# A change to a kernel

A Trainium2 kernel in raw Bass. Each change is traced through the code before it is run; then its result is given, and at the end why.

## The inputs

From the reference program:

~~~python
D_MODEL = 1024
BATCH = 1
SEQ = 256
DEPTH = 2
N_META = 16
ATT_BLOCK = 128
ATT_HEADS = 16
ATT_HEAD_DIM = 64
DN_HEADS = 8
DN_HEAD_DIM = 128
DN_CONV = 4
DN_CHUNK = 64
FFN_DIM = 2816
FFN_CONV = 3
N_ATTN_LAYERS = (DEPTH + 1) // 2
N_DN_LAYERS = DEPTH // 2
ATT_HD = ATT_HEADS * ATT_HEAD_DIM
DN_HD = DN_HEADS * DN_HEAD_DIM
ATT_IN = 4 * ATT_HD + ATT_HEADS
DN_IN = 4 * DN_HD + 2 * DN_HEADS
EPS = 1e-6
NEG = -1e30
N_A = DEPTH // 2
N_B = DEPTH - N_A
H_A = 16
NOPE_A = 64
ROPE_A = 32
V_A = 64
Q_LORA = 768
KV_LORA = 256
WIDTH_A = H_A * V_A
QBLOCK = 128
H_B = 16
HD_B = 64
WIDTH_B = H_B * HD_B
MOBA_BLOCK = 256
MOBA_TOPK = 3
QCHUNK = 8
THETA = 10000.0
LN_EPS = 1e-5
RMS_EPS = 1e-6
ALPHA = (2 * DEPTH) ** 0.25
BETA = (8 * DEPTH) ** (-0.25)
_drawn_inputs = setup_inputs
def setup_inputs(seed=0):
    out = dict(first_inputs(seed))
    for name, value in second_inputs(seed + 1).items():
        if name != "x":
            out[name + "_2"] = value
    return out
def setup_inputs(seed=0):
    import zlib
    import numpy as np
    out = dict(_drawn_inputs(seed))
    spreads = {}
    factors = {'mla_q_norm_2': 8.0, 'mla_kv_norm_2': 8.0}
    for name, (base, spread) in spreads.items():
        noise = np.random.default_rng([zlib.crc32(name.encode()), seed]).standard_normal(out[name].shape)
        drawn = base * np.exp(spread * noise) if base else spread * noise
        out[name] = __import__('jax').numpy.asarray(drawn.astype(out[name].dtype))
    for name, factor in factors.items():
        out[name] = (out[name] * factor).astype(out[name].dtype)
    return out
~~~

## The kernel

This version passes the check below. Parts that the changes do not touch are left out, as marked.

~~~python
from contextlib import ExitStack
import numpy as np
import concourse.bass as bass
from concourse import mybir
F32 = mybir.dt.float32
F32R = mybir.dt.float32r
ALU = mybir.AluOpType
ACT = mybir.ActivationFunctionType
AX = mybir.AxisListType.X
P = 128
D = 1024
KT = D // P
META = 16
SEQ = 256
T = META + SEQ
# ... lines 16 to 19 left out
DNH = 8
C = 96
NC = 3
TP = C * NC
PAD = TP - T
# ... lines 25 to 91 left out
    at, where = 0, {}
# ... lines 93 to 101 left out
    at, where = 0, {}
# ... lines 103 to 116 left out
class Steps:
    def __init__(self, eng, sem):
        self.eng, self.sem, self.base, self.n = eng, sem, 0, 0
    def __call__(self, ins):
        ins.then_inc(self.sem, 1)
# ... lines 122 to 126 left out
        before = self.base + self.n
# ... lines 128 to 132 left out
def wait(eng, sem, value):
    if not isinstance(value, int) or value > 0:
        eng.wait_ge(sem, value)
def build(nc, x, table, params, w, out):
    tcol, tw = table_columns()
    pcol, pw = param_columns()
    unit0, at = {}, 0
# ... lines 140 to 143 left out
    with ctx:
        def sb(name, shape, rows=P):
            return ctx.enter_context(nc.sbuf_tensor(name, [rows, *shape], F32))
        def sem(name):
            return ctx.enter_context(nc.semaphore(name))
        banks = ctx.enter_context(nc.psum_tensor("banks", [P, 8, 512], F32))
        bank = [banks[:, i, :] for i in range(8)]
        ARENA = 73600
        X_AT, O_AT = ARENA, ARENA + 2 * 4 * KT * T
        SLAB = O_AT + 2 * 4 * KT * T
        slab_at = (nc.sbuf_base + 63) // 64 * 64
        ctx.enter_context(nc.sbuf_tensor("slab", [P, SLAB // 4 + 16], F32))
# ... lines 156 to 171 left out
        put_x, put_o = Place(X_AT, O_AT), Place(O_AT, SLAB)
        x_hi, x_lo = put_x("x_hi", [KT, T], dtype=F32R), put_x("x_lo", [KT, T], dtype=F32R)
# ... lines 174 to 198 left out
        act_step, dve_step, pool_step = sem("act_step"), sem("dve_step"), sem("pool_step")
# ... lines 200 to 204 left out
        put = Place(0, ARENA)
# ... lines 206 to 211 left out
        v_f = put("v_f", [T])
        gate, o_tmp = put("gate", [T]), put("o_tmp", [T])
        s_m = put("s_m", [2, 432])
        p_e = put("p_e", [2, 432])
        mx, rs, ri = put("mx", [2, 3]), put("rs", [2, 3]), put("ri", [2, 3])
        pt = put("pt", [2, 384])
        pt0 = put("pt0", [2, T], META)
        sp_a, sp_b, sp_c = (put(n, [T], 64) for n in ("sp_a", "sp_b", "sp_c"))
        rest = put.at
        SC = META + META + P + T
        rows_a = put("rows_a", [2, SC], P, F32R)
        c_2 = put("c_2", [SC])
        put.at = rest
        lat_op = put("lat_hi", [KT, T], dtype=F32R), put("lat_lo", [KT, T], dtype=F32R)
        kr_raw, kr_cos, kr_sin = (put(n, [SEQ]) for n in ("kr_raw", "kr_cos", "kr_sin"))
        q_copied, k_copied = sem("q_copied"), sem("k_copied")
        q_side, k_side = sem("q_side"), sem("k_side")
        qk_root = sem("qk_root")
        q_ready, k_ready, v_ready, gate_ready, th_ready = (sem(n) for n in (
            "q_ready", "k_ready", "v_ready", "gate_ready", "th_ready"))
        vf_ready, vt_done = sem("vf_ready"), sem("vt_done")
        o_ready, lat_ready, lat_hi_ready, lat_t = sem("o_ready"), sem("lat_ready"), sem("lat_hi_ready"), sem("lat_t")
        s_done, s_taken, max_ready, exp_done, p_ready = (sem(n) for n in (
            "s_done", "s_taken", "max_ready", "exp_done", "p_ready"))
        pt_done, pt_taken, o_done, o_taken = (sem(n) for n in ("pt_done", "pt_taken", "o_done", "o_taken"))
        small_done, rows_ready, kr_seen, kr_rot, kr_ready = (sem(n) for n in (
            "small_done", "rows_ready", "kr_seen", "kr_rot", "kr_ready"))
        ln_scaled = sem("ln_scaled")
        z_known, ln_done = sem("z_known"), sem("ln_done")
        put = Place(0, ARENA)
        hid_op = put("hid_hi", [FT, T], dtype=F32R), put("hid_lo", [FT, T], dtype=F32R)
        g_y, u_y, g_e, hid = (put(n, [2, T]) for n in ("g_y", "u_y", "g_e", "hid"))
        prod_ready, hid_hi_ready = sem("prod_ready"), sem("hid_hi_ready")
        tap_ready, conv_done, gelu_done, hid_ready = (sem(n) for n in (
            "tap_ready", "conv_done", "gelu_done", "hid_ready"))
        put = Place(0, ARENA)
        rows_d = put("rows_d", [DNH, TP], dtype=F32R)
        put.at = 0
        d_in = put("d_in", [DNH, TP], C)
        d_tr = put("d_tr", [DNH, TP], C)
        put.at -= 4 * DNH * TP
# ... lines 253 to 259 stand in the diff
        vb_all = put("vb_all", [DNH, NC, P], C)
        later_r = put("later_r", [TP], C, F32R)
        ident_r, gc_neg_r = put("ident_r", [C], C, F32R), put("gc_neg_r", [C], P, F32R)
        bg_two = put("bg_two", [TP])
        bg = put("bg", [TP])
        bg_t = put("bg_t", [NC, 64], C)
        eg_t, nbz = put("eg_t", [NC, DNH], C), put("nbz", [NC, DNH], C)
        g_last = put("g_last", [DNH, NC])
        put_o.at = O_AT
        kd_all = put_o("kd_all", [DNH, NC, P], C)
        g_pad = put_o("g_pad", [TP], 64)
        inv_at = put_o.at
        sd_a, sd_b, sd_c = (put_o(n, [T], 64) for n in ("sd_a", "sd_b", "sd_c"))
        put_o.at = inv_at
# ... lines 274 to 281 stand in the diff
        neg_a = sb("neg_a", [1], 64)
        o_raw = kn_all
        dn = {n: sem("dn_" + n) for n in (
            "tap", "conv", "sq", "ssq", "root", "inv", "gate", "bq", "bk", "row", "diff", "kn", "qn", "vt", "vt_out",
            "kk", "qq", "kt", "kt_out", "dec", "erow", "at", "qk", "qd", "raw", "negexp", "fixed", "two", "rows", "bg", "bgt",
            "pair", "clear", "x", "x_out", "dd", "d", "t", "d_in", "ks", "r", "u", "u_out", "o", "o_out", "s_up", "s_new",
            "osq", "osum", "oroot", "ohi", "olo", "oinv", "onorm", "ospread", "zero", "pads", "bgt_out", "eg", "ot")}
        block = ctx.enter_context(nc.Block())
        out_names = [n for n, kind, _ in STREAM if kind in ("out", "down")]
        out_stage = {n: i for i, n in enumerate(out_names)}
        def chunk(name, u, q):
            return u * 4 + (4 * unit0[name] + q)
        def chunk_width(name, q):
            return CHUNKS[KIND[name]][q]
        def split_hi(act, name, u, q):
            n, wd = chunk(name, u, q), chunk_width(name, q)
            act.wait_ge(loaded[q], u * 16 + 16 * (unit0[name] + 1))
            if unit0[name] or not isinstance(u, int) or u:
                act.wait_ge(chunk_used, n - 3)
            nc.scalar.activation(w_hi[:, q, 0:wd], raw[:, q, 0:wd], ACT.Copy).then_inc(hi_done, 1)
        def split_lo(dve, name, u, q):
            n, wd = chunk(name, u, q), chunk_width(name, q)
            dve.wait_ge(hi_done, n + 1)
            nc.vector.tensor_tensor(w_lo[:, q, 0:wd], raw[:, q, 0:wd], w_hi[:, q, 0:wd].bitcast(F32),
                                    ALU.subtract).then_inc(lo_done, 1)
        def following(name, u):
            if isinstance(u, int) and u == UNITS[name] - 1:
                return (NEXT[name], 0) if name in NEXT else None
            return name, u + 1
        def weights_here(pe, name, u, q):
            pe.wait_ge(lo_done, chunk(name, u, q) + 1)
        def product(dst, q, w0, src, k, cols, first, last, m_cols=P):
            c0, c1 = cols
            hi, lo = w_hi[:, q, w0:w0 + m_cols], w_lo[:, q, w0:w0 + m_cols]
            nc.tensor.matmul(dst, hi, src[0][:, k, c0:c1], start=first, stop=False)
            nc.tensor.matmul(dst, hi, src[1][:, k, c0:c1], start=False, stop=False)
            return nc.tensor.matmul(dst, lo, src[0][:, k, c0:c1], start=False, stop=last)
        @block.sync
        def _(sp):
            half = KT // 2
            sp.dma_start(h[:, 0:half], x[:, 0:half]).then_inc(tokens_in[0], 16)
            sp.dma_start(tab[:, 0:early], table[:, 0:early]).then_inc(s_in, 16)
# ... lines 324 to 365 left out
        def spread_of(cols):
            return banks[:, 4:8, SPREAD_AT:SPREAD_AT + width(cols)]
        def square(act, src, name, j, cols):
            n = sq0[name] + j
            wait(act, sq_used, n - SLOTS + 1)
# ... lines 371 to 384 left out
        def spread_pe(pe, name):
# ... lines 386 to 389 left out
            for g in range(GROUPS):
                r = slice(ROW * g, ROW * (g + 1))
                mm = nc.tensor.matmul(bank[4 + g][:, SPREAD_AT:SPREAD_AT + n_t], ones[r, :], src[r, 0:n_t], start=True, stop=True)
            mm.then_inc(spread_done, 1)
        def prime(act, name):
            n = PRIMES.index(name)
            wait(act, primed, n)
# ... lines 397 to 569 left out
        def out_act(act, wname, norm, cols):
            c0, c1 = cols
            split = out_splits(act, split_hi, wname)
            def tile(j, r):
# ... lines 574 to 579 left out
                wait(act, sq_used, n - 1)
# ... lines 581 to 668 left out
        def pe_project(pe, f, p, aw):
# ... lines 670 to 684 left out
            def queries():
                wait(pe, q_ready, g)
                feature("q", bank[0][:, 0:c1 - c0]).then_inc(chunk_used, 1)
            def keys():
                if f == 1:
                    feature("q1", bank[0][:, 256:512]).then_inc(chunk_used, 1)
                wait(pe, k_ready, g)
# ... lines 692 to 710 left out
            def values():
                wait(pe, v_ready, g)
# ... lines 713 to 717 left out
                for b, (b0, b1) in enumerate(blocks(f)):
                    dst = bank[2][:, b * P:(b + 1) * P]
                    for k in range(n):
                        hi, lo = (t_[:, t0 + k, b0:b0 + P] for t_ in op)
                        wk = slice(w0 + k * P, w0 + (k + 1) * P)
# ... lines 723 to 726 left out
            def gates(part=range(KT)):
                if 0 in part:
                    wait(pe, gate_ready, g)
# ... lines 730 to 742 left out
        def pe_scores(pe, f, p):
# ... lines 744 to 747 left out
            wait(pe, o_taken, g)
            wait(pe, pt_taken, 2 * g)
# ... lines 750 to 757 left out
            for b, ((q0, q1), (s0, s1)) in enumerate(part):
                for hh in range(2):
                    dst, n = bank[5 - hh][:, s0:s1], s1 - s0
                    r = slice(64 * hh, 64 * hh + 64)
# ... lines 762 to 786 left out
        def pe_outputs(pe, f, p):
# ... lines 788 to 790 left out
            if f == 0:
                part = [(slice(0, META), 0, (0, T), None), (slice(0, P), 1, (META, T), (0, 256)),
                        (slice(0, P), 2, (META + P, T), (256, 384))]
            else:
                part = [(slice(0, P), 0, (0, 256), (0, 256)), (slice(0, P), 1, (128, 256), (256, 384))]
# ... lines 796 to 851 left out
        def attention_act(act, st, f):
# ... lines 853 to 878 left out
            def roots(p):
                if f == 0:
                    g = p
                    act.wait_ge(q_side, g + 1)
                    wait(act, q_ready, g)
                    nc.scalar.activation(q_sq[:, 0:n], bank[0][:, 0:n], ACT.Sqrt, bias=eps["rms"], scale=1.0 / 64).then_inc(qk_root, 1)
                    act.wait_ge(k_side, g + 1)
                    wait(act, k_ready, g)
                    nc.scalar.activation(k_sq[:, 0:n], bank[1][:, 0:n], ACT.Sqrt, bias=eps["rms"], scale=1.0 / 64).then_inc(qk_root, 1)
            def exps(p):
                g = p + 8 * f
                for hh in range(2):
                    act.wait_ge(max_ready, 2 * g + hh + 1)
                    bl = list(enumerate(zip(blocks(f), s_cols(f))))
                    for b, ((q0, q1), (s0, s1)) in bl:
                        r = slice(0, q1 - q0)
                        ins = nc.scalar.activation(p_e[r, hh, s0:s1], s_m[r, hh, s0:s1], ACT.Exp, bias=mx[r, hh, b:b + 1],
                                                   scale=SCALE[f], accum_out=rs[r, hh, b:b + 1])
                        if b == len(bl) - 1:
                            ins.then_inc(exp_done, 1)
                        else:
                            st(ins)
# ... lines 901 to 915 left out
            def value_copy(p):
# ... lines 917 to 929 left out
                wait(act, gate_ready, g)
# ... lines 931 to 967 left out
        def attention_dve(dve, st, f):
# ... lines 969 to 972 left out
            def maxima(p):
# ... lines 974 to 976 left out
                for hh in range(2):
                    dve.wait_ge(s_done, 2 * g + hh + 1)
                    src = bank[5 - hh]
                    if f == 0:
                        r = slice(0, META)
# ... lines 982 to 988 left out
                    for b, ((q0, q1), (s0, s1)) in enumerate(zip(blocks(f), sc)):
                        r = slice(0, q1 - q0)
# ... lines 991 to 993 left out
            def norm(p, which):
# ... lines 995 to 1005 left out
                if which == "q":
                    wait(dve, k_ready, g)
# ... lines 1008 to 1017 left out
                src, rr = bank[bk][:, 0:n], slice(0, P)
# ... lines 1019 to 1034 left out
            def bias_rows(p):
                if f == 0:
                    st.settle()
                    for hh in range(2):
                        ins = nc.vector.tensor_scalar(rows_a[:, hh, :], c_2[:], tb("own_head_a")[:, bass.ds(p * 2 + hh, 1)], None,
                                                      ALU.mult)
                    ins.then_inc(rows_ready, 1)
            def probs(p):
                g = p + 8 * f
                for hh in range(2):
# ... lines 1045 to 1047 left out
                    for b, ((q0, q1), (s0, s1)) in enumerate(zip(blocks(f), sc)):
                        r = slice(0, q1 - q0)
                        ins = nc.vector.tensor_scalar(p_e[r, hh, s0:s1], p_e[r, hh, s0:s1], ri[r, hh, b:b + 1], None, ALU.mult)
                        if b == len(sc) - 1:
                            ins.then_inc(p_ready, 1)
            def outputs(p):
                g = p + 8 * f
                dve.wait_ge(o_done, g + 1)
                wait(dve, o_ready, g)
# ... lines 1057 to 1064 left out
            def gates(p):
                g = p + 8 * f
                dve.wait_ge(th_ready, g + 1)
                wait(dve, o_taken, g)
# ... lines 1069 to 1076 left out
            if f == 0:
                z, full = sp_c[0:16], slice(SC - T, SC)
# ... lines 1079 to 1186 left out
        def ffn_dve(dve, st, f):
            o0 = 0 if f == 0 else META
            def step(u, r):
# ... lines 1190 to 1192 left out
                for back in (1, 2):
                    lo = max(o0, back)
                    for half, y in ((0, g_y), (1, u_y)):
                        ins = nc.vector.scalar_tensor_tensor(y[:, r, lo:T], bank[2 * r + half][:, lo - back:T - back],
                                                             conv_w(f, j, half, 2 - back), y[:, r, lo:T], ALU.mult, ALU.add)
                        if back == 1:
                            st(ins)
                        elif half == 1:
                            ins.then_inc(conv_done, 1)
# ... lines 1202 to 1231 left out
        def dn_pe(pe):
# ... lines 1233 to 1235 left out
                for k in range(KT):
                    mm = product(dst[:, 0:T], which, k * P, x_op, k, (0, T), k == 0, k == KT - 1)
                mm.then_inc(chunk_used, 1)
            def head_sum(d, which):
                pos = d + 32 * which
                pe.wait_ge(dn["sq"], 2 * d + which + 1)
                nc.tensor.matmul(bank[7][0:ROWS, 0:T], tb("one_of")[:, ROWS - pos:2 * ROWS - pos], (q_sq, k_sq)[which][:, 0:T],
                                 start=d == 0 and which == 0, stop=d == DNH - 1 and which == 1).then_inc(dn["ssq"], 1)
            def project(d):
                for which in range(4):
                    if which == 3:
                        pe.wait_ge(dn["gate"], d) if d else pe.wait_ge(dn["raw"], 2)
                    elif d >= 2:
                        pe.wait_ge(dn["conv"], 3 * (d - 2) + which + 1)
                    feature(d, which)
                    if d and which < 2:
                        head_sum(d - 1, which)
            def spread(h):
                if h == 0:
                    pe.wait_ge(dn["inv"], 4)
                    pe.wait_ge(dn["rows"], 2)
                    pe.wait_ge(dn["fixed"], 2)
                wait(pe, dn["qn"], h)
                wait(pe, dn["kn"], h)
                nc.tensor.matmul(bank[1][:, 0:T], sel_r[:, h, :], inv_r[:, 1, :], start=True, stop=True).then_inc(dn["bk"], 1)
                nc.tensor.matmul(bank[0][:, 0:T], sel_r[:, h, :], inv_r[:, 0, :], start=True, stop=True).then_inc(dn["bq"], 1)
                wait(pe, dn["dec"], h)
                gc_of = sum_gc_r[:, 0:C]
                nc.tensor.matmul(bank[5][0:C, 0:TP], gc_of, rows_d[:, h, :], start=True, stop=False)
                for c in range(NC):
                    cc = slice(c * C, (c + 1) * C)
                    nc.tensor.matmul(bank[5][0:C, cc], rows_d[:, h, cc], gc_neg_r[:], start=False, stop=False)
                nc.tensor.matmul(bank[5][0:C, 0:TP], ident_r[:], later_r[:], start=False, stop=True).then_inc(dn["diff"], 1)
                wait(pe, dn["erow"], h)
                nc.tensor.matmul(bank[4][:, 0:TP], sum_gc_r, rows_d[:, h, :], start=True, stop=True).then_inc(dn["row"], 1)
            def turn_values(h):
                wait(pe, dn["vt_out"], h)
                if h >= GAP_HEADS:
                    pe.wait_ge(dn["kt_out"], NC * h)
                for c in range(NC):
                    mm = nc.tensor.transpose(bank[2][0:C, c * P:(c + 1) * P], v_all[:, h, c * C:(c + 1) * C], ident)
# ... lines 1277 to 1293 stand in the diff
                    mm = nc.tensor.transpose(bank[2][0:C, c * P:(c + 1) * P], kn_all[:, h, c * C:(c + 1) * C], ident)
                mm.then_inc(dn["kt"], 1)
            small_pe(pe, "w_beta_a", bank[3][:, 0:T], 64)
            for d in range(DNH):
                project(d)
            pe.wait_ge(dn["conv"], 3 * (DNH - 1))
            pe.wait_ge(dn["bg"], 2)
            for c in range(NC):
                mm = nc.tensor.transpose(bank[1][0:C, c * 64:(c + 1) * 64], bg[0:64, c * C:(c + 1) * C], ident[0:64, 0:64])
            mm.then_inc(dn["bgt"], 1)
            for which in range(2):
                head_sum(DNH - 1, which)
            for h in range(GAP_HEADS):
                turn_values(h)
            pe.wait_ge(dn["bgt_out"], 1)
            spread(0)
            for h in range(DNH):
                if h + 1 < DNH:
                    spread(h + 1)
                if h >= GAP_HEADS:
                    turn_values(h)
                prepare(h)
            pe.wait_ge(dn["kt_out"], NC * DNH)
            def x_of(n):
                pe.wait_ge(dn["d_in"], n - DNH + 1)
                wait(pe, dn["x_out"], n - DNH - 1)
                for c in range(NC):
                    cc = slice(c * C, (c + 1) * C)
                    mm = nc.tensor.matmul(bank[n % 2][0:C, cc], a_tr[:, n % DNH, cc], d_in[:, n % DNH, cc], start=True, stop=True)
                mm.then_inc(dn["x"], 1)
            def update(n):
                pe.wait_ge(dn["x_out"], n - DNH + 1)
                pe.wait_ge(dn["d"], n - 1)
                for c in range(NC):
                    cc = slice(c * C, (c + 1) * C)
                    mm = nc.tensor.matmul(bank[2 + n % 2][0:C, cc], x_slot(n)[:, cc], d_tr[:, n % DNH, cc], start=True, stop=True)
                mm.then_inc(dn["dd"], 1)
            def turn(n):
                pe.wait_ge(dn["d"], n + 1)
                wait(pe, dn["d_in"], n - 1)
                for c in range(NC):
                    cc = slice(c * C, (c + 1) * C)
                    mm = nc.tensor.transpose(bank[4 + n % 2][0:C, cc], d_tr[:, n % DNH, cc], ident[0:C, 0:C])
# ... lines 1337 to 1355 left out
            for c in range(NC):
                cc = slice(c * C, (c + 1) * C)
                def first_half(hd):
                    g = c * DNH + hd
                    if c:
                        pe.wait_ge(dn["s_new"], g - DNH + 1)
                        wait(pe, dn["r"], g - 1 - DNH)
                        nc.tensor.matmul(bank[hd % 2][0:C, 0:P], kn_all[:, hd, cc], s_t[:, hd, :], start=True,
                                         stop=True).then_inc(dn["ks"], 1)
                def second_half(hd):
# ... lines 1366 to 1373 left out
                    wait(pe, dn["u_out"], g - 1)
                    nc.tensor.matmul(bank[2 + hd % 2][0:C, 0:P], d_tr[:, hd, cc], rhs, start=True, stop=True).then_inc(dn["u"], 1)
                def third(hd):
                    g = c * DNH + hd
                    pe.wait_ge(dn["u_out"], g + 1)
                    wait(pe, dn["o_out"], g - 1)
                    if c:
                        nc.tensor.matmul(bank[4 + hd % 2][:, 0:C], s_t[:, hd, :], qd_all[:, hd, cc], start=True, stop=False)
                    nc.tensor.matmul(bank[4 + hd % 2][:, 0:C], u_st[:, hd % 2, :], qk_all[:, hd, cc], start=c == 0,
                                     stop=True).then_inc(dn["o"], 1)
                    if c < NC - 1:
                        wait(pe, dn["s_new"], g - 1)
# ... lines 1386 to 1396 left out
            def spread_o(hd):
                n_t, (b0, at) = width(TAIL), O_SPREAD[hd]
                for g in range(GROUPS):
                    r = slice(ROW * g, ROW * (g + 1))
# ... lines 1401 to 1428 left out
        def dn_act(act, st):
            bb = slice(32, 40)
# ... lines 1431 to 1433 left out
            nc.scalar.activation(bg[0:8, PAD:TP], bank[3][0:8, 0:T], ACT.Copy).then_inc(dn["raw"], 1)
            def tap(d, which, dst):
                act.wait_ge(chunk_used, chunk("w_dn", d, which) + 1)
                nc.scalar.activation(dst[:, d, PAD:TP], dn_bank(d, which)[:, 0:T], ACT.Copy,
                                     scale=dn_conv_w(d, which, 3)).then_inc(dn["tap"], 1)
            def silu_sq(d, which, y, s):
                act.wait_ge(dn["conv"], 3 * d + which + 1)
                st(nc.scalar.activation(y[:, d, PAD:TP], y[:, d, PAD:TP], ACT.Silu))
                st.settle()
                wait(act, dn["ssq"], 2 * (d - 1) + which + 1)
                nc.scalar.activation(s[:, 0:T], y[:, d, PAD:TP], ACT.Square).then_inc(dn["sq"], 1)
            def project(d):
                after = following("w_dn", d)
                tap(d, 0, qd_all)
                split_hi(act, *after, 0)
                tap(d, 1, kn_all)
                silu_sq(d, 0, qd_all, q_sq)
                split_hi(act, *after, 1)
                tap(d, 2, v_all)
                silu_sq(d, 1, kn_all, k_sq)
                split_hi(act, *after, 2)
                act.wait_ge(dn["conv"], 3 * d + 3)
                st(nc.scalar.activation(v_all[:, d, PAD:TP], v_all[:, d, PAD:TP], ACT.Silu))
# ... lines 1457 to 1468 left out
            def fixed_operands():
# ... lines 1470 to 1474 left out
                nc.scalar.activation(bg[0:8, PAD:TP], bg[0:8, PAD:TP], ACT.Sigmoid).then_inc(dn["bg"], 1)
# ... lines 1476 to 1478 left out
            def decays(h):
                act.wait_ge(dn["diff"], h + 1)
                wait(act, dn["qk"], h - 1)
                wait(act, dn["kt_out"], NC * (h - 1))
                nc.scalar.activation(dec[:, h % 2, :], bank[5][0:C, 0:TP], ACT.Exp).then_inc(dn["dec"], 1)
                act.wait_ge(dn["row"], h + 1)
                wait(act, dn["qd"], h - 1)
                st.settle()
                nc.scalar.activation(e_row[:, h % 2, :], bank[4][:, 0:TP], ACT.Exp).then_inc(dn["erow"], 1)
                act.wait_ge(dn["erow"], h + 1)
                st(nc.scalar.activation(g_last[:, h, :], e_row[:, h % 2, :].rearrange("p (c t) -> p c t", c=NC)[:, :, C - 1],
                                        ACT.Copy))
            def key_copies(h):
                act.wait_ge(dn["kt"], h + 1)
                act.wait_ge(dn["dec"], h + 1)
                for c in range(NC):
                    nc.scalar.activation(kd_all[:, h, c, :], bank[2][0:C, c * P:(c + 1) * P], ACT.Copy,
                                         scale=dec[:, h % 2, (c + 1) * C - 1:(c + 1) * C]).then_inc(dn["kt_out"], 1)
# ... lines 1497 to 1508 left out
            nc.scalar.activation(bg_t[:], bank[1][0:C, 0:NC * 64], ACT.Copy).then_inc(dn["bgt_out"], 1)
# ... lines 1510 to 1512 left out
            nc.scalar.activation(eg_t[:], bg_t[:, :, 32:40], ACT.Exp).then_inc(dn["eg"], 1)
# ... lines 1514 to 1520 left out
            for n in range((LEVELS - 1) * DNH):
                act.wait_ge(dn["t"], n + 1)
                src, dst = by_chunk(bank[4 + n % 2][0:C, 0:TP]), by_chunk(d_in[:, n % DNH, :])
# ... lines 1524 to 1526 left out
            for c in range(NC):
                for hd in range(DNH + (1 if c < NC - 1 else 2)):
                    if hd < DNH:
# ... lines 1530 to 1534 left out
                        nc.scalar.activation(u_st[:, hd % 2, :], bank[2 + hd % 2][0:C, 0:P], ACT.Copy,
                                             scale=bg_t[:, c, hd:hd + 1]).then_inc(dn["u_out"], 1)
# ... lines 1537 to 1541 left out
                    if c == NC - 1 and hd >= 2:
                        act.wait_ge(dn["o_out"], 2 * DNH + hd - 1)
                        wait(act, dn["osum"], hd - 3)
                        nc.scalar.activation(sq[:, hd % 2, TAIL[0]:T], o_raw[:, hd - 2, PAD + TAIL[0]:TP],
# ... lines 1546 to 1553 left out
        def dn_dve(dve, st):
            bb = slice(32, 40)
# ... lines 1556 to 1559 left out
            def conv(d, which, y):
                dve.wait_ge(dn["tap"], 3 * d + which + 1)
                for back in (1, 2, 3):
                    ins = nc.vector.scalar_tensor_tensor(y[:, d, PAD + back:TP], dn_bank(d, which)[:, 0:T - back],
                                                         dn_conv_w(d, which, 3 - back), y[:, d, PAD + back:TP], ALU.mult, ALU.add)
                    if back < 3:
                        st(ins)
                        st.settle()
                    else:
                        ins.then_inc(dn["conv"], 1)
            def project(d):
                after = following("w_dn", d)
                conv(d, 0, qd_all)
                split_lo(dve, *after, 0)
                conv(d, 1, kn_all)
                split_lo(dve, *after, 1)
                conv(d, 2, v_all)
                split_lo(dve, *after, 2)
                split_lo(dve, *after, 3)
            def gates():
                dve.wait_ge(dn["negexp"], 1)
                st(nc.vector.tensor_scalar(neg_a[bb], neg_a[bb], -1.0, None, ALU.mult))
                dve.wait_ge(ln_done, 2)
                st(nc.vector.scalar_tensor_tensor(sd_c[bb], sd_c[bb], 0.0, sd_a[bb], ALU.max, ALU.add))
                st.settle()
                st(nc.vector.tensor_scalar(g_pad[bb, PAD:TP], sd_c[bb], neg_a[bb], None, ALU.mult))
                st.settle()
                for c in range(NC):
                    cc = slice(c * C, (c + 1) * C)
                    ins = nc.vector.tensor_tensor_scan(bg[bb, cc], one_row[bb, 0:C], g_pad[bb, cc], 0.0, ALU.mult, ALU.add)
                    st(ins) if c < NC - 1 else ins.then_inc(dn["bg"], 1)
            def two_parts():
                dve.wait_ge(dn["bg"], 2)
                st.settle()
                st(nc.vector.tensor_copy(rows_d[0:64, 0, :], bg[0:64]))
                st.settle()
                st(nc.vector.tensor_copy(bg_two[0:64], rows_d[0:64, 0, :].bitcast(F32)))
                st(nc.vector.tensor_tensor(bg_two[64:128], bg[0:64], rows_d[0:64, 0, :].bitcast(F32), ALU.subtract))
            def own_rows():
                st.settle()
                nc.vector.tensor_tensor(rows_d[:], bg_two[:].unsqueeze(1).to_broadcast([P, DNH, TP]),
                                        tb("own_head").unsqueeze(2).to_broadcast([P, DNH, TP]), ALU.mult).then_inc(dn["rows"], 1)
            def selectors():
                nc.vector.tensor_tensor(sel_r[:], ones.unsqueeze(1).to_broadcast([P, DNH, P]),
                                        tb("own_head").unsqueeze(2).to_broadcast([P, DNH, P]), ALU.mult).then_inc(dn["rows"], 1)
# ... lines 1605 to 1611 stand in the diff
                    nc.vector.tensor_copy(inv_r[r, which, :], rstd[r, 0:T]).then_inc(dn["inv"], 1)
                for which in range(2):
                    r, lo = slice(32 * which, 32 * which + 8), slice(64 + 32 * which, 72 + 32 * which)
                    dve.wait_ge(dn["inv"], which + 1)
                    nc.vector.tensor_tensor(inv_r[lo, which, :], rstd[r, 0:T], inv_r[r, which, :].bitcast(F32),
                                            ALU.subtract).then_inc(dn["inv"], 1)
                dve.wait_ge(dn["eg"], 1)
                st(nc.vector.tensor_scalar(nbz[:], eg_t[:], -1.0, None, ALU.mult))
            def normalise(h):
# ... lines 1621 to 1628 stand in the diff
                dve.wait_ge(dn["dec"], h + 1)
# ... lines 1630 to 1643 stand in the diff
                    gates()
                if d == 4:
                    two_parts()
                if d == 5:
                    own_rows()
                if d == 6:
                    selectors()
            inverses()
            normalise(0)
            for h in range(DNH):
                if h + 1 < DNH:
                    normalise(h + 1)
                prep(h)
            st.settle()
            dve.wait_ge(dn["kt_out"], NC * DNH)
            for n in range(DNH):
                dve.wait_ge(dn["pair"], n + 1)
                nc.vector.tensor_tensor(by_chunk(d_tr[:, n, :]), tb("ident_c").unsqueeze(1).to_broadcast([C, NC, C]),
                                        by_chunk(x_st[:, n % 4, :]), ALU.subtract).then_inc(dn["d"], 1)
            for n in range(DNH, LEVELS * DNH + 1):
                if n < LEVELS * DNH:
                    lv = n // DNH
                    dve.wait_ge(dn["clear"], lv)
                    wait(dve, dn["dd"], n - DNH - 1)
                    dve.wait_ge(dn["x"], n - DNH + 1)
                    masks = tb("levels")[:, (lv - 1) * C:lv * C].unsqueeze(1).to_broadcast([C, NC, C])
                    nc.vector.tensor_tensor(lower(by_chunk(x_slot(n)), lv), lower(by_chunk(bank[n % 2][0:C, 0:TP]), lv),
                                            lower(masks, lv), ALU.mult).then_inc(dn["x_out"], 1)
                if n > DNH:
                    k, lv = n - 1, (n - 1) // DNH
                    dve.wait_ge(dn["dd"], k - DNH + 1)
                    nc.vector.tensor_tensor(upper(by_chunk(d_tr[:, k % DNH, :]), lv), upper(by_chunk(d_tr[:, k % DNH, :]), lv),
                                            upper(by_chunk(bank[2 + k % 2][0:C, 0:TP]), lv), ALU.subtract).then_inc(dn["d"], 1)
            for c in range(NC):
                def residual(hd):
                    g = (c - 1) * DNH + hd
                    dve.wait_ge(dn["ks"], g + 1)
                    dve.wait_ge(dn["u"], c * DNH + hd - 1)
                    nc.vector.scalar_tensor_tensor(r_st[:, hd % 2, :], bank[hd % 2][0:C, 0:P], nbz[:, c, hd:hd + 1],
                                                   vb_all[:, hd, c, :], ALU.mult, ALU.add).then_inc(dn["r"], 1)
                def state(hd):
                    g = c * DNH + hd
# ... lines 1686 to 1689 left out
                        nc.vector.scalar_tensor_tensor(s_t[:, hd, :], s_t[:, hd, :], g_last[:, hd, c:c + 1],
                                                       bank[6 + hd % 2][:, 0:P], ALU.mult, ALU.add).then_inc(dn["s_new"], 1)
                def gated(hd):
                    dve.wait_ge(dn["o_out"], 2 * DNH + hd + 1)
                    nc.vector.tensor_tensor(o_gate[:, hd, TAIL[0]:T], o_raw[:, hd, PAD + TAIL[0]:TP], o_gate[:, hd, TAIL[0]:T],
                                            ALU.mult).then_inc(dn["ot"], 1)
                for hd in range(DNH + (2 if c < NC - 1 else 4)):
                    if hd < DNH and c:
                        residual(hd)
                    if 2 <= hd < DNH + 2 and c < NC - 1:
                        state(hd - 2)
                    if c == NC - 1 and hd >= 4:
                        gated(hd - 4)
            dve.wait_ge(dn["oroot"], 1)
            n_t = width(TAIL)
            nc.vector.reciprocal(rstd[:, 0:n_t], root[:, 0:n_t]).then_inc(dn["oinv"], 1)
            dve.wait_ge(dn["ot"], DNH)
            for hd in range(DNH + 1):
                if hd < DNH:
                    dve.wait_ge(dn["ospread"], DNH if hd else 1)
                    b0, at = O_SPREAD[hd]
                    o_cols = grouped(o_gate[:, hd, TAIL[0]:T])
                    nc.vector.scalar_tensor_tensor(o_cols, o_cols, pr("o_gain"), banks[:, b0:b0 + 4, at:at + n_t],
                                                   ALU.mult, ALU.mult).then_inc(dn["onorm"], 1)
                if hd:
                    dve.wait_ge(dn["ohi"], hd)
                    nc.vector.tensor_tensor(o_lo[:, hd - 1, TAIL[0]:T], o_gate[:, hd - 1, TAIL[0]:T],
                                            o_hi[:, hd - 1, TAIL[0]:T].bitcast(F32), ALU.subtract).then_inc(dn["olo"], 1)
            out_dve(dve, "w_dn_out")
        def by_chunk(ap):
            return ap.rearrange("p (c t) -> p c t", c=NC)
        def x_slot(n):
            return x_st[:, n // DNH % 2 * 2 + n % 2, :]
        def half_of(ap, lv, which):
            b = 1 << lv
            if C % (2 * b):
                return ap[:, :, 0:b] if which == 0 else ap[:, :, b:min(2 * b, C)]
            return ap.rearrange("p c (n a b) -> p c n a b", a=2, b=b)[:, :, :, which, :]
        def lower(ap, lv):
            return half_of(ap, lv, 0)
        def upper(ap, lv):
# ... lines 1731 to 1737 stand in the diff
                    pool.wait_ge(dn["d"], n - 3)
                nc.gpsimd.tensor_tensor(by_chunk(x_st[:, n % 4, :]), by_chunk(a_tr[:, n, :]),
                                        tb("pairs").unsqueeze(1).to_broadcast([C, NC, C]), ALU.mult).then_inc(dn["pair"], 1)
            for lv in range(1, LEVELS):
                pool.wait_ge(dn["d"], DNH)
                if lv >= 3:
                    pool.wait_ge(dn["dd"], (lv - 2) * DNH)
                half = lv % 2 * 2
                nc.gpsimd.memset(x_st[:, half:half + 2, :], 0.0).then_inc(dn["clear"], 1)
        def latent_pe(pe):
            c0, c1 = META, T
            two_products(pe, "w_latent", (bank[0][:, c0:c1], bank[1][:, c0:c1]), (c0, c1), X_BASE["post3"])
            lat_sum(pe, 0)
            for j in range(2, KT):
                pe.wait_ge(sq_ready, sq0["lat_q"] + j - 1)
                weights_here(pe, "w_latent", j // 4, j % 4)
                for k in range(KT):
                    if j == KT - 1 and k == KT // 2:
                        spread_pe(pe, "lat_q")
                    mm = product(bank[j % 2][:, c0:c1], j % 4, k * P, x_op, k, (c0, c1), k == 0, k == KT - 1)
                mm.then_inc(chunk_used, 1)
                lat_sum(pe, j - 1)
            lat_sum(pe, KT - 1)
            small_pe(pe, "w_k_rope", bank[3][:, c0:c1], P)
            pe.wait_ge(lat_t, QL)
            spread_pe(pe, "lat_kv")
            pe.wait_ge(kr_seen, 1)
            nc.tensor.matmul(bank[3][:, c0:c1], tb("rot32"), kr_raw[:], start=True, stop=True).then_inc(kr_rot, 1)
        def lat_sum(pe, j):
            if j < QL:
                sum_tile(pe, "lat_q", j, QL, (META, T), where=7)
            else:
                sum_tile(pe, "lat_kv", j - QL, KVL, (META, T), where=2)
        z_lat = sem("z_lat")
        def latent_act(act, st):
            c0, c1 = META, T
            x_split_act(act, h, (c0, c1), X_BASE["post3"], (h_ready, 3 * KT))
            split = out_splits(act, split_hi, "w_latent")
            def tile(j):
                act.wait_ge(chunk_used, out_tile_done("w_latent", j))
                nc.scalar.activation(m[:, j, c0:c1], bank[j % 2][:, c0:c1], ACT.Copy).then_inc(z_lat, 1)
# ... lines 1779 to 1922 left out
            st(nc.vector.memset(rs[:], 1.0))
            st(nc.vector.memset(mx[:], 0.0))
            st.settle()
            dve.wait_ge(s_in, 32)
            for q in range(4):
                split_lo(dve, "w_forget", 0, q)
            pre_norm_dve(dve, st, "pre0", gains["pre0"], FULL)
            small_splits(dve, split_lo, "w_forget")
            attention_dve(dve, st, 0)
            out_dve(dve, "w_attn_out")
            dve.wait_ge(m_ready, KT)
            post_norm_dve(dve, st, "post0", gains["post0"], FULL)
            dve.wait_ge(h_ready, 8)
            pre_norm_dve(dve, st, "pre1", gains["pre1"], FULL)
            ffn_dve(dve, st, 0)
            dve.wait_ge(m_ready, 2 * KT)
            post_norm_dve(dve, st, "post1", gains["post1"], FULL)
            dve.wait_ge(h_ready, 16)
            pre_norm_dve(dve, st, "pre2", gains["pre2"], FULL)
            dn_dve(dve, st)
            dve.wait_ge(m_ready, 3 * KT)
            post_norm_dve(dve, st, "post2", gains["post2"], TAIL)
            dve.wait_ge(h_ready, 24)
            pre_norm_dve(dve, st, "pre3", gains["pre3"], TAIL)
            ffn_dve(dve, st, 1)
            dve.wait_ge(m_ready, 4 * KT)
            post_norm_dve(dve, st, "post3", gains["post3"], LAST)
            latent_dve(dve, st)
            st(nc.vector.memset(rs[:], 1.0))
            st(nc.vector.memset(mx[:], 0.0))
            st.settle()
            attention_dve(dve, st, 1)
            ln_dve(dve, st, "w_mla_out", 1)
            attention_dve(dve, st, 2)
            ln_dve(dve, st, "w_moba_out", 2)
        @block.gpsimd
        def _(pool):
            ffn_pool(pool, 0)
            pool.wait_ge(chunk_used, chunk("w_down0", KT - 1, 3) + 1)
            nc.gpsimd.memset(bg[:], 0.0)
            nc.gpsimd.memset(g_pad[:], 0.0)
            nc.gpsimd.memset(qd_all[:, :, 0:PAD], 0.0)
            nc.gpsimd.memset(kn_all[:, :, 0:PAD], 0.0)
            nc.gpsimd.memset(v_all[:, :, 0:PAD], 0.0).then_inc(dn["zero"], 1)
            pool.wait_ge(dn["bg"], 2)
            nc.gpsimd.memset(inv_r[:].bitcast(F32), 0.0)
            dn_pool(pool)
            ffn_pool(pool, 1)
def lay_out(inp):
    f32 = np.float32
    def cols(wm, c0, n):
        b = wm[:, c0:c0 + n]
        return b.reshape(b.shape[0] // P, P, n).transpose(1, 0, 2).reshape(P, -1)
    def units(lists):
        return np.ascontiguousarray(np.stack([np.concatenate(x, 1) for x in lists])).astype(f32, copy=False)
    def outs(wm):
        return units([[cols(wm, (4 * u + q) * P, P) for q in range(4)] for u in range(2)])
    w = {}
    wa = inp["attn_w_in"][0]
    w["w_attn"] = units([[cols(wa, s * D + p * P, P) for s in range(4)] for p in range(PAIRS)])
    w["w_attn_out"] = outs(inp["attn_w_out"][0])
    wd = inp["dn_w_in"][0]
    w["w_dn"] = units([[cols(wd, s * D + p * P, P) for s in range(4)] for p in range(DNH)])
    w["w_dn_out"] = outs(inp["dn_w_out"][0])
    for f in range(2):
        up, down = inp["ffn_w_up"][f], inp["ffn_w_down"][f]
        w[f"w_up{f}"] = units([[cols(up, half * FFN + (2 * u + r) * P, P) for r in range(2) for half in range(2)]
                               for u in range(FT // 2)])
        w[f"w_down{f}"] = units([[cols(down, j * P, P)] for j in range(KT)])
    wm = inp["mla_w_in_2"][0]
    w["w_latent"] = outs(wm[:, 0:D])
    uq, ukv = inp["mla_w_uq_2"][0], inp["mla_w_ukv_2"][0]
    def gather(wm_, parts):
        return cols(np.concatenate([wm_[:, c:c + n] for c, n in parts], 1), 0, sum(n for _, n in parts))
    w["w_mla"] = units([[
        gather(uq, [(2 * p * 96, 96), (2 * p * 96 + 80, 16), (2 * p * 96 + 64, 16)]),
        gather(uq, [((2 * p + 1) * 96 + 64, 32), ((2 * p + 1) * 96 + 80, 16), ((2 * p + 1) * 96 + 64, 16),
                    ((2 * p + 1) * 96, 64)]),
        gather(ukv, [((2 * p + i) * 128, 64) for i in range(2)]),
        gather(ukv, [((2 * p + i) * 128 + 64, 64) for i in range(2)]),
        cols(wm, D + 32 + p * P, P)] for p in range(PAIRS)])
    w["w_mla_out"] = outs(inp["mla_w_o_2"][0])
    kv, wi = inp["moba_w_kv_2"], inp["moba_w_in_2"][0]
    w["w_moba"] = units([[cols(wi, p * P, P), cols(kv, p * P, P), cols(kv, D + p * P, P), cols(wi, D + p * P, P)]
                         for p in range(PAIRS)])
    w["w_moba_out"] = outs(inp["moba_w_o_2"][0])
    where, width = param_columns()
    par = np.zeros((P, width), f32)
    def put(name, a, r0=0):
        at, n = where[name]
        a = a.reshape(a.shape[0], -1)
        assert a.shape[1] == n, (name, a.shape, n)
        par[r0:r0 + a.shape[0], at:at + n] = a
# ... lines 2016 to 2047 left out
        rows, at, n = table_columns()[0][name]
# ... lines 2049 to 2058 left out
~~~

## The check

Each version is built for the chip and then run in the instruction-level simulator with its race detector on. The run must end, and the outputs must be finite and agree with the reference within bounds. A version can fail by a data race, a semaphore race, a deadlock, NaN or inf, wrong values, a read of memory that it has not written, or a refusal by the build. The simulator fills memory that was never written with NaN and refuses most reads of bytes that still belong to an earlier tile.

## Change 1, to the kernel above

~~~diff
--- before.py
+++ after.py
@@ -253,7 +253,9 @@
         sel_r = put("sel_r", [DNH, P], dtype=F32R)
         put.at += 4 * DNH * (TP - P)
         a_tr = put("a_tr", [DNH, TP], C)
-        kn_all, qd_all = put("kn_all", [DNH, TP]), put("qd_all", [DNH, TP])
+        kq_all = put("kq_all", [DNH, 2, TP])
+        kn_all, qd_all = kq_all[:, :, 0, :], kq_all[:, :, 1, :]
+        kq_psum = banks[0:C, 6:8, :].rearrange("p b t -> p (b t)")[:, 0:NC * 2 * P].rearrange("p (c t) -> p c t", c=NC)
         qk_all = put("qk_all", [DNH, TP], C)
         put.at -= 4 * DNH * TP
         v_all = put("v_all", [DNH, TP])
@@ -274,8 +276,8 @@
         inv_r = put_o("inv_r", [2, T], dtype=F32R)
         put_x.at = X_AT
         x_st = put_x("x_st", [4, TP], C)
-        q_st, e_row, dec = put_x("q_st", [2, TP]), put_x("e_row", [2, TP]), put_x("dec", [2, TP], C)
-        put_x.at -= 3 * 4 * 2 * TP
+        e_row, dec = put_x("e_row", [2, TP]), put_x("dec", [2, TP], C)
+        put_x.at -= 2 * 4 * 2 * TP
         s_t = put_x("s_t", [DNH, P])
         r_st, u_st = put_x("r_st", [2, P], C), put_x("u_st", [2, P], C)
         o_gate = m
@@ -1277,17 +1279,13 @@
                 mm.then_inc(dn["vt"], 1)
             def prepare(h):
                 pe.wait_ge(dn["kn"], h + 1)
+                pe.wait_ge(dn["qn"], h + 1)
                 wait(pe, dn["at"], h)
-                for c in range(NC):
-                    cc = slice(c * C, (c + 1) * C)
-                    mm = nc.tensor.matmul(bank[6][0:C, cc], kn_all[:, h, cc], kn_all[:, h, cc], start=True, stop=True)
-                mm.then_inc(dn["kk"], 1)
-                pe.wait_ge(dn["qn"], h + 1)
                 wait(pe, dn["qk"], h)
                 for c in range(NC):
                     cc = slice(c * C, (c + 1) * C)
-                    mm = nc.tensor.matmul(bank[7][0:C, cc], kn_all[:, h, cc], q_st[:, h % 2, cc], start=True, stop=True)
-                mm.then_inc(dn["qq"], 1)
+                    mm = nc.tensor.matmul(kq_psum[:, c, 0:2 * C], kn_all[:, h, cc], kq_all[:, h, :, cc], start=True, stop=True)
+                mm.then_inc(dn["kk"], 1)
                 pe.wait_ge(dn["vt_out"], max(h + 1, GAP_HEADS))
                 wait(pe, dn["kt_out"], NC * h)
                 for c in range(NC):
@@ -1605,7 +1603,6 @@
             def inverses():
                 dve.wait_ge(dn["root"], 1)
                 st(nc.vector.reciprocal(rstd[0:ROWS, 0:T], root[0:ROWS, 0:T]))
-                dve.wait_ge(dn["pads"], 1)
                 st.settle()
                 for which in range(2):
                     r = slice(32 * which, 32 * which + 8)
@@ -1621,8 +1618,7 @@
                 dve.wait_ge(dn["bk"], h + 1)
                 nc.vector.tensor_tensor(kn_all[:, h, PAD:TP], kn_all[:, h, PAD:TP], bank[1][:, 0:T], ALU.mult).then_inc(dn["kn"], 1)
                 dve.wait_ge(dn["bq"], h + 1)
-                wait(dve, dn["qd"], h - 1)
-                nc.vector.scalar_tensor_tensor(q_st[:, h % 2, PAD:TP], qd_all[:, h, PAD:TP], P ** -0.5, bank[0][:, 0:T],
+                nc.vector.scalar_tensor_tensor(qd_all[:, h, PAD:TP], qd_all[:, h, PAD:TP], P ** -0.5, bank[0][:, 0:T],
                                                ALU.mult, ALU.mult).then_inc(dn["qn"], 1)
             def prep(h):
                 dve.wait_ge(dn["kk"], h + 1)
@@ -1630,14 +1626,13 @@
                 dve.wait_ge(dn["bgt_out"], 1)
                 for c in range(NC):
                     cc = slice(c * C, (c + 1) * C)
-                    ins = nc.vector.scalar_tensor_tensor(a_tr[:, h, cc], bank[6][0:C, cc], bg_t[:, c, h:h + 1], dec[:, h % 2, cc],
+                    ins = nc.vector.scalar_tensor_tensor(a_tr[:, h, cc], kq_psum[:, c, 0:C], bg_t[:, c, h:h + 1], dec[:, h % 2, cc],
                                                          ALU.mult, ALU.mult)
                     st(ins) if c < NC - 1 else ins.then_inc(dn["at"], 1)
                 dve.wait_ge(dn["erow"], h + 1)
                 dve.wait_ge(dn["qn"], h + 1)
-                nc.vector.tensor_tensor(qd_all[:, h, :], q_st[:, h % 2, :], e_row[:, h % 2, :], ALU.mult).then_inc(dn["qd"], 1)
-                dve.wait_ge(dn["qq"], h + 1)
-                nc.vector.tensor_tensor(qk_all[:, h, :], bank[7][0:C, 0:TP], dec[:, h % 2, :], ALU.mult).then_inc(dn["qk"], 1)
+                nc.vector.tensor_tensor(qd_all[:, h, :], qd_all[:, h, :], e_row[:, h % 2, :], ALU.mult).then_inc(dn["qd"], 1)
+                nc.vector.tensor_tensor(by_chunk(qk_all[:, h, :]), kq_psum[:, :, C:2 * C], by_chunk(dec[:, h % 2, :]), ALU.mult).then_inc(dn["qk"], 1)
             for d in range(DNH):
                 project(d)
                 if d == 3:
@@ -1731,7 +1726,6 @@
             return half_of(ap, lv, 1)
         def dn_pool(pool):
             pool.wait_ge(chunk_used, chunk("w_dn", DNH - 1, 3) + 1)
-            nc.gpsimd.memset(q_st[:, :, 0:PAD], 0.0).then_inc(dn["pads"], 1)
             for n in range(DNH):
                 pool.wait_ge(dn["at"], n + 1)
                 if n >= 4:
~~~

### Trace

1. The hunks, in diff order.
 - Layout: `kn_all` and `qd_all` become interleaved views of `kq_all` [8, 2, 288]. `kq_psum` is a view of banks 6 and 7.
 - `put_x`: `q_st` is gone, so `e_row` and `dec` move down 576 words. The rewind is 2·4·2·TP.
 - `prepare`: two matmul sets become one per chunk. `qq` is dropped and `kk` covers both.
 - `inverses`: the wait on `dn["pads"]` is removed.
 - `normalise`: q is written in place into `qd_all`, and the wait on `qd` is removed.
 - `prep`: it reads `kq_psum`; `qd_all` is multiplied in place; the wait on `qq` is gone.
 - `dn_pool`: the `q_st` memset and its `pads` increment are removed.

2. SBUF layout of `kq_all`. It takes 8·2·288 = 4608 words, the same as two [8, 288] tiles, so `qk_all` and `v_all` keep their addresses. Head h has k at word 2h·288 and q at (2h+1)·288. Uses such as `kn_all[:, h, cc]` and `qd_all[:, :, 0:PAD]` go through the views, so they follow the new stride. `o_raw = kn_all` follows too. The total does not grow.

3. PSUM view. `kq_psum` has 768 columns in chunks of 256. Chunk 0 writes bank 6 columns 0:192, chunk 1 bank 6 columns 256:448, chunk 2 bank 7 columns 0:192. Does any output cross the 512-column bank edge? No: 448 < 512, and chunk 2 starts at column 512 of the view. Two `start=True` matmuls share bank 6, and the second clears the first's written bits. The Trainium skill's PSUM page says that this clears bits, not data, and neither group accumulates later, so chunk 0's values stand. The moving operand `kq_all[:, h, :, cc]` is [128, 2, 96], 192 columns against an output of 192, with partitions from dim 0 only. The operand is legal as far as the skill states.

4. Reuse of banks 6 and 7. For h=0, bank 7 held `head_sum` results. `spread(0)` waits `dn["inv"]` at 4, which follows `root`, so that use is past. For h=1, PE waits `at` ≥ 1 and `qk` ≥ 1. Both reads of `kq_psum` for head 0 carry or precede those increments. For h=7 it waits for 7 and 7. Could DVE read before the last matmul? `dve.wait_ge(dn["kk"], h + 1)` hangs on chunk 2's matmul, and matmuls complete in program order. Banks are closed.

5. In-place q. `normalise(h)` reads and writes the same `qd_all[:, h, PAD:TP]`, with its other tensor input in PSUM. PE reads it after `pe.wait_ge(dn["qn"], h + 1)`. `prep(h)` then overwrites head h with the product by `e_row`. Can that land before PE has read q? No: `kk` ≥ h+1 is the completion of the matmuls that read it. DVE's own read-after-write is held by `dve.wait_ge(dn["qn"], h + 1)`. The removed `qd` wait guarded a `q_st` slot reused every two heads, and that slot no longer exists.

6. Pad columns of q. PAD = 288 − 272 = 16. Formerly `q_st[:, :, 0:PAD]` was zeroed in `dn_pool`. Now columns 0:16 of `qd_all` are read, and Pool zeroes them in `nc.gpsimd.memset(qd_all[:, :, 0:PAD], 0.0)`. Tap, conv and silu write only from PAD on. `zero` is raised on the later `v_all` memset, and each Q7 core runs its instructions in FIFO order, so the `qd_all` and `kn_all` pads share that signal. The line that waits on `zero` is left out. Pads are written, in any case, under the name that is read.

7. The `put_x` aliases. Relative to the end of `x_st`: `e_row` is 0:576, `dec` 576:1152, `s_t` 0:1024, `r_st` 1024:1280, `u_st` 1280:1536. `e_row` now lies over `x_hi`, which the last `project` read. ACT writes `e_row` after `row`, a later PE matmul, so that is ordered. `s_t` is written after all `prep` calls on DVE and after the `kt_out` wait at 24. The `g_last` reads of `e_row` on ACT come before the `u_out` work that feeds the state. No overlap in time shows.

8. The removed `pads` wait. Did it guard only `q_st`? Pool's stream is:
 `pool.wait_ge(dn["bg"], 2)`
 `nc.gpsimd.memset(inv_r[:].bitcast(F32), 0.0)`
 `dn_pool(pool)`.
 The `inv_r` memset has no increment of its own. In the old code the next Pool engine instruction was the `q_st` memset carrying `pads`, and its completion implied that of the `inv_r` memset. `inverses` waited on `pads` just before `nc.vector.tensor_copy(inv_r[r, which, :], rstd[r, 0:T])`. So the wait also ordered DVE's write of `inv_r` after Pool's zeroing of the whole tile.

9. Is another edge left? After the change Pool's first increment past the `inv_r` memset is `pair`, on `tensor_tensor` for n=0. That one sits behind `pool.wait_ge(dn["at"], n + 1)`, and `at` comes from `prep(0)`, after `inverses`. So no semaphore that DVE can wait on before `inverses` carries the memset's completion.
 `inverses` waits `root` (ACT's chain from `head_sum`), and `st.settle()` concerns DVE's own step semaphore. The `bg` wait points the other way: DVE and ACT release Pool, and nothing returns. `zero` precedes the memset in Pool's order, so it cannot cover it.

10. Consequence. Pool's memset of [128, 2·272] and DVE's copies into rows 0:8 and 32:40 and residues into rows 64:72 and 96:104 write the same bytes unordered. PE's `inv_r[:, 1, :]` and `inv_r[:, 0, :]` reads in `spread(0)`, gated by `inv` ≥ 4, are unordered with the memset too. In time the memset probably ends early, since `bg` reaches 2 after about d=3, so values may be right. The race detector looks at ordering, and there is none.

11. Deadlock check. The `pads` and `qq` waits go together with their increments. `prepare(h)` needs `qn` h+1, issued by `normalise(h)` before `prep(h)`. For h=0, PE issues `spread(0)`, `spread(1)`, `prepare(0)`; `spread(1)` waits `dec` and `erow` at 1, which ACT supplies after `diff` and `row`. No cycle shows in the printed lines.

12. Weighing. The PSUM packing and in-place q hold. The missing edge on `inv_r` exists on every schedule and is met at `inverses`, before any `prepare`. The forecast is a data race between Pool's memset of `inv_r` and DVE's writes to it (and PE's reads).

Verdict before the run: it fails with a data race (chance of passing: 5 in 100).

### Result

The version failed with a data race.

~~~text
RaceCondition: Single-core race (core 0)
WRITE(inv_r_107) without proper synchronization with prior op WRITE(inv_r_107) which is Pool instruction #33, but this WRITE is only synchronized with Pool instructions through #32.
Prior Instruction I-12152 :  PL Memset wait:S[dn_bg]>=2 out=[dt.float32@inv_r_107_set:[[544, 128], [1, 544]]] mode=Const constant=0 
Current Instruction I-10520 : DVE TensorCopy wait:S[dve_step]>=233 out=[dt.float32r@inv_r_107_set:[[544, 8], [1, 272]]] in=[dt.float32@rstd_set:[[272, 8], [1, 272]]]  update:S[dn_inv]++1
~~~

## Trying a fix

Steps 8 and 9 found it. Pool #33 is the `inv_r` memset, and #32, likely the `v_all` memset that raises `zero`, is the last one DVE had waited past. Current is the `tensor_copy` in `inverses`. The memset must itself raise `pads`, and `inverses` must wait for it.

~~~diff
--- before.py
+++ after.py
@@ -1604,4 +1604,5 @@
                 dve.wait_ge(dn["root"], 1)
                 st(nc.vector.reciprocal(rstd[0:ROWS, 0:T], root[0:ROWS, 0:T]))
+                dve.wait_ge(dn["pads"], 1)
                 st.settle()
                 for which in range(2):
@@ -1960,5 +1961,5 @@
             nc.gpsimd.memset(v_all[:, :, 0:PAD], 0.0).then_inc(dn["zero"], 1)
             pool.wait_ge(dn["bg"], 2)
-            nc.gpsimd.memset(inv_r[:].bitcast(F32), 0.0)
+            nc.gpsimd.memset(inv_r[:].bitcast(F32), 0.0).then_inc(dn["pads"], 1)
             dn_pool(pool)
             ffn_pool(pool, 1)
~~~

The memset's completion now gates both copies and both residues, and PE's reads follow through `inv` at 4. `pads` is still declared and rises once, to the 1 awaited. Pool needs only `bg` at 2, which precedes `inverses`, so no cycle arises. What remains is a fault the race hid, in the two-bank products, the in-place q or the moved `dec`. The trace found those sound, so a pass is likely. Chance of passing: 89 in 100.

The patched version passed the check.

The pass confirms that counting the `inv_r` memset and waiting before `inv_r`'s copies cures the fault; the patched version was not run on a chip. Only the freedom to start those copies earlier is given up; the packing, in-place q and removed `q_st` stay. "Pool needs only `bg` at 2" is false: `pool.wait_ge(chunk_used, chunk("w_down0", KT - 1, 3) + 1)` also precedes the memset.

## Why change 1 failed

Two engines' writes to the same bytes need a semaphore path; the message states that this pair lacks proper synchronization, and the Trainium skill's architecture page calls unsynced access by independent engines a real hazard. Before the change, the `q_st` memset's `pads` increment, from the same start partition on the same cores, covered `inv_r`. On a chip a late memset would zero the inverses. Released about when `gates()` ends at d=3, it would probably win; not run.

The trace in hindsight. The forecast was right, by the real cause. Step 8 decided it by listing what the removed `pads` wait ordered besides `q_st`, and step 9 by finding no other edge. The doubt in step 6, that the line which waits on `zero` is left out, is answered for the simulator: the patched version passes with the pads of `qd_all` read in place. The same pass supports, in the simulator, the packed banks (steps 3 and 4), the in-place q (step 5), the aliases (step 7) and the absence of a cycle (step 11). Step 10's timing remark was an estimate. No second fault appeared.

To carry over. When a buffer is removed along with its memset and the semaphore on that memset, check which earlier uncounted writes on the same engine that increment also covered, and whether any other wait still orders them before their next writer or reader.
